# A change to a kernel

A Trainium2 kernel in raw Bass. Each change is traced through the code before it is run; then its result is given, and at the end why.

## The inputs

From the reference program:

~~~python
D_MODEL = 1024
BATCH = 1
SEQ = 512
DEPTH = 2
CHUNK = 64
N_A_LAYERS = DEPTH // 2
N_B_LAYERS = DEPTH - N_A_LAYERS
RWKV_HEAD = 64
RWKV_HEADS = D_MODEL // RWKV_HEAD
DECAY_LORA = 64
A_LORA = 64
GATE_LORA = 160
LNX_EPS = 64e-5
DA_HEAD_DIM = 64
DA_HEADS = D_MODEL // (2 * DA_HEAD_DIM)
DA_V_DIM = 2 * DA_HEAD_DIM
ROPE_DIM = DA_HEAD_DIM // 4
ROPE_THETA = 500000.0
Q_BLOCK = 128
SUBLN_EPS = 1e-5
D_FF = ((8 * D_MODEL + 3 * 256 - 1) // (3 * 256)) * 256
NORM_EPS = 1e-6
MIX_WIDTH = D_MODEL
BRANCH = MIX_WIDTH // 2
GLA_HEADS = 4
GLA_DK = BRANCH // 2 // GLA_HEADS
GLA_DV = BRANCH // GLA_HEADS
GLA_RANK = 16
GLA_TAU = 16.0
GLA_CHUNK = 64
SGU_GROUPS = 4
SGU_CHUNK = 128
SGU_CH = BRANCH // SGU_GROUPS
RET_HEADS = 4
RET_DK = BRANCH // 2 // RET_HEADS
RET_DV = BRANCH // RET_HEADS
RET_CHUNK = 128
ROPE_BASE = 10000.0
POOL_WINDOWS = (2, 4, 8, 16)
POOL_CH = BRANCH // len(POOL_WINDOWS)
DN_ALPHA = (2 * DEPTH) ** 0.25
DN_BETA = (8 * DEPTH) ** -0.25
LN_EPS = 1e-5
def setup_inputs(seed=0):
    out = dict(first_inputs(seed))
    for name, value in second_inputs(seed + 1).items():
        if name != "x":
            out[name + "_2"] = value
    return out
def setup_inputs(seed=0):
    import zlib
    import numpy as np
    out = dict(_drawn_inputs(seed))
    spreads = {}
    factors = {'rw_w1': 3.249,
     'rw_w2': 3.244,
     'rw_lnx_w': 3.751,
     'kv_g': 3.315,
     'k_norm_g': 5.156,
     'da_q_norm_g': 4.976,
     'da_lam_q2': 3.169,
     'da_subln_g': 5.336,
     'l0_b_a_2': 8.0,
     'l0_gla_norm_g_2': 3.67,
     'l0_sgu_ln_g_2': 8.0,
     'l0_sgu_ln_b_2': 31.238,
     'l0_b_s_2': 3.28,
     'l1_ret_norm_g_2': 3.806,
     'l1_pool_scale_2': 8.0,
     'l1_ln_b_2': 2.806}
    for name, (base, spread) in spreads.items():
        noise = np.random.default_rng([zlib.crc32(name.encode()), seed]).standard_normal(out[name].shape)
        drawn = base * np.exp(spread * noise) if base else spread * noise
        out[name] = __import__('jax').numpy.asarray(drawn.astype(out[name].dtype))
    for name, factor in factors.items():
        out[name] = (out[name] * factor).astype(out[name].dtype)
    return out
~~~

## The kernel

This version passes the check below. Parts that the changes do not touch are left out, as marked.

~~~python
from contextlib import ExitStack
import numpy as np
import concourse.bass as bass
from concourse import mybir
F32 = mybir.dt.float32
F32R = mybir.dt.float32r
BF16 = mybir.dt.bfloat16
I32 = mybir.dt.int32
ALU = mybir.AluOpType
ACT = mybir.ActivationFunctionType
AX = mybir.AxisListType
P = 128
S = 512
D = 1024
KT = D // P
# ... lines 16 to 18 left out
HEADS, HN = 16, 64
CH = 64
# ... lines 21 to 23 left out
EXPW = float(np.exp(-0.5))
# ... lines 25 to 37 left out
def host_constants():
# ... lines 39 to 87 left out
    keep = np.ones((P, S), np.float32)
    keep[:, ::CH] = 0.0
# ... lines 90 to 104 left out
    return {"c_main": c, "c_heads": heads, "c_levels": lv.reshape(P, len(CORE_MASKS) * CH), "c_keep": keep,
# ... lines 106 to 118 left out
MU_R, MU_W, MU_K, MU_V, MU_A, MU_G = range(6)
# ... lines 120 to 145 left out
def make_plan():
# ... lines 147 to 149 left out
    pl.product("g1", 1, 1, 1, 8, "A")
# ... lines 151 to 169 left out
X_LAST = ("k", "r", "g1", "v", "o", "gu0", "q", "kv", "ao", "gu1", "ega", "eo", "ogc", "oo")
# ... lines 171 to 184 left out
class Jobs:
    def __init__(self):
# ... lines 187 to 189 left out
        self.before = {}
        self.user = {}
    def add(self, key, banks, eng):
        banks = (banks,) if isinstance(banks, int) else tuple(banks)
        self.n[eng] += 1
        self.info[key] = (banks, eng, len(self.order), self.n[eng])
        self.before[key] = [self.user[b] for b in banks if b in self.user]
        for b in banks:
            self.user[b] = ("job", key)
        self.order.append(key)
    def step(self, name):
        for i in range(PL.count[name]):
            s = PL.first[name] + i
            pair = (2 * (s % 2), 2 * (s % 2) + 1)
            self.before[("step", s)] = [self.user[b] for b in pair if b in self.user]
            for b in pair:
                self.user[b] = ("step", s)
LORA_AT = {9 + j: j for j in range(2 * KT)}
SECOND_AT = {25: (0, 1), 26: (2, 3), 27: (4, 5), 28: (6, 7), 29: (8, 9), 30: (10, 11, 12), 31: (13, 14, 15)}
# ... lines 209 to 216 stand in the diff
    ATT_AT[16 + _t] = (("hinv", _t), ("rot", _t - 1)) if _t else (("hinv", 0),)
ATT_AT[16 + KT] = (("rot", KT - 1),)
EVEN_BESIDE = ("eu", "egb", "ega")
EVEN_AT = {1: (("ks", 0),), 31: (("root", 0),), 32: (("wsT", 0),), 33: (("inv", 0),),
           35: (("gorb", 0), ("gorb", 1)), 36: (("gorb", 2), ("gorb", 3)), 37: (("inv", 1),),
           40: (("srb", 0), ("srb", 1)), 41: (("srb", 2), ("srb", 3)),
           42: (("svT", 0),), 43: (("sg", 0), ("svT", 1)), 44: (("sg", 1), ("svT", 2)),
           45: (("sg", 2), ("svT", 3)), 46: (("sg", 3),)}
ODD_BESIDE = ("op", "ogd", "ogc")
ODD_AT = {0: (("rt", 0),), 1: (("rt", 1),), 3: (("rt", 2),), 4: (("rt", 3),), 8: (("ks", 0),),
          19: (("win", 0),), 22: (("win", 1),), 24: (("win", 2),), 27: (("win", 3),), 38: (("inv", 0),),
          42: (("rrb", 0), ("rrb", 1)), 43: (("rrb", 2), ("rrb", 3))}
for _t in range(TT):
    for _at, _what in ((3, ("ks", _t + 1)), (4, ("gu", 2 * _t)), (5, ("gu", 2 * _t + 1)), (6, ("go", 2 * _t)),
                       (7, ("go", 2 * _t + 1))):
        if _what != ("ks", TT):
            EVEN_AT[5 * _t + _at] = (_what,)
    for _at, _what in ((10, ("ks", _t + 1)), (11, ("ru", _t)), (13, ("ro", _t))):
# ... lines 235 to 269 left out
def make_jobs():
# ... lines 271 to 275 left out
    for n in ("k", "r", "g1", "v"):
# ... lines 277 to 284 left out
    low, high, third, fourth = (0, 1), (2, 3), (4, 5), (6, 7)
    for tt in range(TT + 1):
        for what, n, *lv in core_slots(tt):
            if what == "B" and n == KT:
                j.add(("bonus",), 5, "A")
            elif what == "AtX":
                j.add(("AtX", n), low, "D")
            elif what == "An":
                j.add(("An", n), high, "D")
            elif what == "At":
                j.add(("At", n), fourth, "D")
            elif what == "G":
                j.add(("G", n, *lv), high if lv[1] else low, "D")
            elif what == "T":
                j.add(("T", n, *lv), high if lv[1] else low, "A")
# ... lines 300 to 315 left out
    for k in range(KT):
# ... lines 317 to 319 left out
        if k % 2:
            s = PL.first["g2"] + k // 2
            pr = (2 * (s % 2), 2 * (s % 2) + 1)
            j.before[("step", s)] = [j.user[b] for b in pr if b in j.user]
# ... lines 324 to 413 left out
NDMA = {"g1": 1, "elr": 1}
def raw_count(n):
    return sum(NDMA.get(PL.slots[q][0], 2) for q in range(n % 2, n + 1, 2))
def regions(n, t):
# ... lines 418 to 421 left out
    if name == "g1":
# ... lines 423 to 428 left out
def pieces(r):
    if len(r.shape) == 3:
        return [r[:, k:k + 1, :] for k in range(r.shape[1])]
    return [r[:, c:c + 256] for c in range(0, r.shape[1], 256)]
def build(nc, t, out):
    JB = make_jobs()
    ctx = ExitStack()
    with ctx:
# ... lines 437 to 451 left out
        def sem(name):
            return ctx.enter_context(nc.semaphore(name))
# ... lines 454 to 489 left out
        rf = a_("rf", [P, KT, S])
        af = a_("af", [P, KT, S])
        u0 = a_("u0", [P, KT, S])
# ... lines 493 to 495 left out
        keep = a_("keep", [P, S])
# ... lines 497 to 612 left out
        raw_full = [sem("raw_full0"), sem("raw_full1")]
        hi_ready = sem("hi_ready")
        lo_ready = sem("lo_ready")
        kstep = sem("kstep")
        step_a, step_d = sem("step_a"), sem("step_d")
        job_done = sem("job_done")
        job_a, job_d = sem("job_a"), sem("job_d")
        xf_ready = sem("xf_ready")
        xhi_ready, xlo_ready = sem("xhi_ready"), sem("xlo_ready")
        sq_ready, sq_used = sem("sq_ready"), sem("sq_used")
        heads_ready = sem("heads_ready")
        dve_seq = sem("dve_seq")
        act_seq = sem("act_seq")
        pool_seq = sem("pool_seq")
        mid_f, mid_h, mid_l = sem("mid_f"), sem("mid_h"), sem("mid_l")
        lora_in = [sem("lora_in0"), sem("lora_in1")]
        lora_hi, lora_lo = sem("lora_hi"), sem("lora_lo")
        ring_half, ring_mixed = sem("ring_half"), sem("ring_mixed")
# ... lines 631 to 637 stand in the diff
        ff_raw, ff_prod = sem("ff_raw"), sem("ff_prod")
        kn_f, kn_h, kn_l = sem("kn_f"), sem("kn_h"), sem("kn_l")
        zero_ready = sem("zero_ready")
        level_ready = sem("level_ready")
        f_ready, at_copied = sem("f_ready"), sem("at_copied")
        sy_done = sem("sy_done")
        s_new = sem("s_new")
        sg_h, sg_l = sem("sg_h"), sem("sg_l")
        gn_q, gn_pe, gn_aff = sem("gn_q"), sem("gn_pe"), sem("gn_aff")
        ff_gate, ff_hi, ff_lo = sem("ff_gate"), sem("ff_hi"), sem("ff_lo")
        out_sem = sem("out_sem")
        hn_a, hn_pe = sem("hn_a"), sem("hn_pe")
        rope_in, lam_in = sem("rope_in"), sem("lam_in")
        lam_row, lam_ready = sem("lam_row"), sem("lam_ready")
        sc_max = sem("sc_max")
        pc_ready = sem("pc_ready")
        hn_rot = sem("hn_rot")
        small_in = sem("small_in")
# ... lines 656 to 682 left out
        def wait_banks(eng, key):
            for kind, what in JB.before[key]:
# ... lines 685 to 726 left out
        def _(sp):
            def weight_src(n):
# ... lines 729 to 748 left out
                if name == "g1":
# ... lines 750 to 761 left out
            def fill_ffn(layer):
                n0 = PL.first_slot[f"gu{layer}"]
                src = t["ffn_w_gu"][layer].rearrange("(k p) (g c) -> p k g c", p=P, g=2)
                with sp.Fori(0, FT // 2) as i:
                    for j in range(2):
                        sp.wait_ge(lo_ready, n0 + j - 1 + 2 * i)
                        d3 = wv(weight_raw[(n0 + j) % 2])
                        for g in range(2):
                            sp.dma_start(d3[:, :, P * g:P * g + P],
                                         src[:, :, g, bass.ds(256 * i + 128 * j, 128)]).then_inc(
                                             raw_full[(n0 + j) % 2], 16)
                n0 = PL.first_slot[f"dn{layer}"]
                wd = t["ffn_w_down"][layer].rearrange("(k p) c -> p k c", p=P)
                with sp.Fori(0, 2) as i:
                    for j in range(6):
                        sp.wait_ge(lo_ready, n0 + j - 1 + 6 * i)
                        ks = 8 if j % 3 < 2 else 6
                        for k0, k1 in ((0, 4), (4, ks)):
                            sp.dma_start(wv(weight_raw[(n0 + j) % 2])[:, k0:k1, :],
                                         wd[:, 8 * (j % 3) + k0:8 * (j % 3) + k1,
                                            bass.ds(512 * i + 256 * (j // 3), 256)]
                                         ).then_inc(raw_full[(n0 + j) % 2], 16)
# ... lines 784 to 807 left out
            sp.dma_start(keep[:, :], t["c_keep"]).then_inc(keep_in, 16)
# ... lines 809 to 815 left out
            for name in ("r", "g1", "v"):
# ... lines 817 to 837 left out
            fill_product("oq")
            wait_product(sp, "eo")
            sp.dma_start(posi[:, :], t["positions_2"].to_broadcast([P, S])).then_inc(pos_in, 16)
            sp.dma_start(cret[:, :], t["c_ret"]).then_inc(odd_in, 16)
            sp.dma_start(wpl[:, :, :], t["l1_w_pool_2"].rearrange("g c d -> c g d")).then_inc(odd_in, 16)
            for name in ("ok", "ov", "op", "ogd", "ogc", "oo"):
                fill_product(name)
            for i in range(2):
                for tt in range(TT):
                    c = slice(S * i, S * i + S)
                    wait_job(sp, ("out", tt, i))
                    sp.dma_start(out.rearrange("a (t p) d -> p (a t) d", p=P)[:, tt, c], ost[:, tt, c]
                                 ).then_inc(out_sem, 16)
            sp.wait_ge(out_sem, 16 * 2 * TT)
        @block.gpsimd
        def _(pool):
            seq = [0]
            def link(ins):
# ... lines 856 to 866 stand in the diff
                ins.then_inc(lo_ready, 1)
                if len(parts) > 1:
                    pool.wait_ge(lo_ready, n + 1)
            def low_product(name):
                for i in range(sum(1 for q in PL.slots if q[0] == name)):
                    low(PL.first_slot[name] + i)
            def low_ffn(layer):
# ... lines 874 to 903 stand in the diff
                ins = pool.memset(state[i][:, :, :], 0.0)
            ins.then_inc(zero_ready, 1)
            pool.wait_ge(lvl_in, 16)
            for tt in range(TT):
                wait_job(pool, ("AtX", tt))
                for g in range(2):
                    for slot in range(2):
                        part = TT2[1][:, g, slot, 1, :, :]
                        pool.tensor_tensor(part, part, mask("eye", 4), ALU.add).then_inc(f_ready, 1)
                pool.wait_ge(at_copied, tt + 1)
                for lv in range(2, NLV + 1):
                    if lv >= 3:
                        wait_done(pool, ("G", tt, lv - 2, 1))
                    elif tt:
                        wait_done(pool, ("G", tt - 1, 4, 1))
                    pool.tensor_tensor(whole(Lm[(lv + 1) % 2]), whole(At), mask(f"lv{lv}"),
                                       ALU.mult).then_inc(level_ready, 1)
            low_product("g2")
# ... lines 922 to 938 left out
            link(pool.memset(psh[:, :, 0:PAD], 0.0))
            wait_product(pool, "op")
            for g in range(4):
# ... lines 942 to 944 left out
                for i in range(g + 1):
# ... lines 946 to 949 left out
                    if i < g:
                        link(ins)
                    src = dst
                ins.then_inc(win_p, 1)
                if g in (1, 3):
                    low(PL.first_slot["ogc"] + g // 2)
            low_product("oo")
        @block.scalar
        def _(act):
            seq = [0]
            def link(ins):
                seq[0] += 1
                ins.then_inc(act_seq, 1)
                act.wait_ge(act_seq, seq[0])
            def ffn(layer):
                s0, n0 = PL.first[f"gu{layer}"], PL.first_slot[f"gu{layer}"]
                with act.Fori(0, FT // 2) as i:
                    for j in range(2):
                        high(n0 + j + 1, 32 * i, 16 * i)
# ... lines 969 to 973 left out
                n0 = PL.first_slot[f"dn{layer}"]
                with act.Fori(0, 2) as i:
                    for j in range(6):
                        high(n0 + j + 1, 96 * i, 44 * i)
            def high(n, raw_dyn=0, k_dyn=0):
                act.wait_ge(raw_full[n % 2], 16 * raw_count(n) + raw_dyn)
                if n >= 2:
                    act.wait_ge(kstep, slot_end(n - 2) + k_dyn)
                for r, h in zip(regions(n, weight_raw[n % 2]), regions(n, w_hi[n % 2])):
                    last = act.activation(h, r, ACT.Copy)
                last.then_inc(hi_ready, 1)
            def next_slot(s):
                n = PL.steps[s][1]
                if n + 1 < len(PL.slots) and (s == 0 or PL.steps[s - 1][1] != n):
                    high(n + 1)
# ... lines 989 to 1004 left out
            def mix_first(v, mu, k):
# ... lines 1006 to 1012 left out
                act.activation(mixed_at(k), h_sb[:, k, 1:S + 1], ACT.Copy,
                               scale=omu[:, 8 * mu + k:8 * mu + k + 1]).then_inc(mix_half, 1)
            def mix_high(v, mu, after=None):
                mix_first(v, mu, 0)
                mix_first(v, mu, 1)
                for k in range(KT):
                    if k + 2 < KT:
                        mix_first(v, mu, k + 2)
                    x_high1(v, k)
                    if after is not None:
                        after(k)
            def norm_squares(i, v=None):
# ... lines 1025 to 1037 left out
                act.activation(rt[:, :], bank(6), ACT.Sqrt, bias=cst[:, C_EPS6:C_EPS6 + 1],
                               scale=1.0 / D).then_inc(job_a, 1)
            def plain_last(name, dst, then=None, func=ACT.Copy, tokens=False, parts=None):
                for i in range(PL.count[name]):
                    s = PL.first[name] + i
                    next_slot(s)
# ... lines 1044 to 1057 left out
            def head_scale(src, n, at, key, scale, eps, ready, count, hi):
# ... lines 1059 to 1063 left out
                act.activation(rt[0:16, :], psum[0:16, job_banks(key)[0], :], ACT.Sqrt, bias=cst[0:16, eps:eps + 1],
                               scale=scale).then_inc(job_a, 1)
                act.wait_ge(ready, count)
                act.activation(hi[:, :], rt[0:16, :], ACT.Copy).then_inc(kn_h, 1)
            def layer_norm(n):
                name = ("eo", "oo")[n]
                for i in range(PL.count[name]):
                    next_slot(PL.first[name] + i)
# ... lines 1072 to 1077 left out
                act.activation(rt[:, :], bank(7), ACT.Sqrt, bias=cst[:, C_EPS5:C_EPS5 + 1],
                               scale=1.0 / D).then_inc(job_a, 1)
# ... lines 1080 to 1086 left out
            def odd_angles():
                act.wait_ge(ang_d, 1)
                act.activation(csn[:, 1, :], orw[:, 0, :], ACT.Sin)
                act.activation(csn[:, 0, :], orw[:, 0, :], ACT.Sin, scale=0.5).then_inc(ang_a, 1)
# ... lines 1091 to 1095 left out
            high(0)
            high(1)
# ... lines 1098 to 1103 left out
            def ring_first(j):
# ... lines 1105 to 1109 left out
                act.activation(mixed_at(j), h_sb[:, j % KT, 1:S + 1], ACT.Copy,
                               scale=omu[:, mu:mu + 1]).then_inc(ring_half, 1)
            def ring_high(j):
                if j + 2 < 2 * KT:
                    ring_first(j + 2)
                act.wait_ge(ring_mixed, j + 1)
                if j >= RING:
                    wait_ring_used(act, j - RING)
                act.activation(ring_hi[:, j % RING, :], mixed_at(j), ACT.Copy).then_inc(ring_xh, 1)
            def low_rank(n, func):
                rows, key = halves(n), ("first", n)
                wait_done(act, key)
                act.activation(midf[rows, :], psum[rows, job_banks(key)[0], :], func).then_inc(job_a, 1)
                wait_job(act, key)
                act.activation(mid_hi[rows, :], midf[rows, :], ACT.Copy).then_inc(mid_h, 1)
            def sigmoids(slot):
                for m in SECOND_AT.get(slot, ()):
                    key, k = ("second", m), m % KT
                    wait_done(act, key)
                    act.activation((u0, af)[m // KT][:, k, :], bank(job_banks(key)[0]), ACT.Sigmoid,
                                   bias=pcol(("rw_w0", "rw_a0")[m // KT], k)).then_inc(job_a, 1)
            def keys_out(i):
                s = PL.first["k"] + i
                act.wait_ge(kstep, step_end(s))
                for m in range(2):
                    last = act.activation(kf[:, 2 * i + m, :], bank(step_banks(s)[m]), ACT.Copy)
# ... lines 1136 to 1143 stand in the diff
                               scale=pcol("rw_k_a", k)).then_inc(k_gain, 1)
                act.activation(pchunk[:, k, :], rf[:, k, CH - 1:S:CH], ACT.Exp, scale=-EXPW)
                act.activation(grow[k % 2][:, :], rf[:, k, :], ACT.Exp, scale=EXPW).then_inc(k_grow, 1)
                act.wait_ge(k_grow, k + 1)
                act.activation(rf[:, k, :], rf[:, k, :], ACT.Exp, scale=-EXPW).then_inc(r_decay, 1)
            lora_high(0)
            mix_high(0, MU_K)
# ... lines 1151 to 1169 stand in the diff
            wait_step(act, PL.first["k"] + 3)
            for i in range(4):
                high(5 + i)
                for k in (2 * i, 2 * i + 1):
                    if k >= 2:
# ... lines 1175 to 1187 stand in the diff
            act.activation(sgf[:, 0, :], bank(b[0]), ACT.Sigmoid)
            act.activation(sgf[96:128, 1, :], psum[96:128, b[1], :], ACT.Sigmoid).then_inc(step_a, 1)
            for i in range(4):
                s = PL.first["v"] + i
                if i < 3:
                    next_slot(s)
                act.wait_ge(kstep, step_end(s))
                b = step_banks(s)
                for m in range(2):
                    last = act.activation(vt[:, 2 * m:2 * m + 2, 256 * i:256 * i + 256],
                                          psum[:, b[m], :].rearrange("p (t c) -> p t c", t=2), ACT.Copy)
                last.then_inc(step_a, 1)
            rn = xf[0:16, 1, :]
            act.wait_ge(lvl_in, 16)
            for tt in range(TT + 1):
                for what, n, *lv in core_slots(tt):
                    if what == "B" and n == KT:
                        wait_done(act, ("bonus",))
# ... lines 1206 to 1241 left out
                    elif what == "YS":
                        key = ("Y", n)
                        wait_done(act, key)
                        act.activation(rf[:, :, CH * n:CH * n + CH],
# ... lines 1246 to 1250 left out
            high(PL.first_slot["g2"])
            high(PL.first_slot["g2"] + 1)
            for k in range(KT):
# ... lines 1254 to 1256 left out
                act.activation(pt8[:, k % 2, :], rf[:, k, :], ACT.Square).then_inc(gn_q, 1)
            wait_done(act, ("gvar",))
            act.activation(rn, psum[0:16, 5, :], ACT.Sqrt, bias=cst[0:16, C_EPSL:C_EPSL + 1],
                           scale=1.0 / HN).then_inc(job_a, 1)
            act.wait_ge(kn_f, 2)
            act.activation(gn_hi[:, :], rn, ACT.Copy).then_inc(kn_h, 1)
            for k in range(KT):
# ... lines 1264 to 1266 left out
                act.activation(pt8[:, 2 + k % 2, :], rf[:, k, :], ACT.Identity, bias=pcol("rw_lnx_b", k),
                               scale=pcol("rw_lnx_w", k)).then_inc(gn_aff, 1)
# ... lines 1269 to 1272 left out
            for i in range(4):
                if PL.first_slot["o"] + 1 + i < len(PL.slots):
                    high(PL.first_slot["o"] + 1 + i)
# ... lines 1276 to 1279 left out
            act.activation(col[:, 0:2], psum[:, 7, 0:2], ACT.Exp).then_inc(job_a, 1)
            norm_squares(2, XV["qin"])
            for i in range(PL.count["q"]):
                next_slot(PL.first["q"] + i)
            x_high(XV["kvin"])
            act.wait_ge(xlo_ready, xready(XV["kvin"], KT - 1))
            def att_part(w, n):
                for what, k in ATT_AT.get(n, ()):
# ... lines 1288 to 1295 left out
                    elif what == "root":
                        key = ("hsq", w)
                        wait_done(act, key)
                        act.activation(rth[:, :], psum[0:16, job_banks(key)[0], :], ACT.Sqrt,
                                       bias=cst[0:16, C_EPS6:C_EPS6 + 1], scale=1.0 / HN).then_inc(job_a, 1)
# ... lines 1301 to 1303 left out
            for i in range(PL.count["kk"]):
                next_slot(PL.first["kk"] + i)
# ... lines 1306 to 1308 left out
            for i in range(PL.count["kv"]):
                s = PL.first["kv"] + i
                next_slot(s)
# ... lines 1312 to 1314 left out
                for tt in range(TT):
                    last = act.activation(av[:, tt, 256 * i:256 * i + 256],
                                          psum[:, step_banks(s)[tt // 2], 256 * (tt % 2):256 * (tt % 2) + 256],
                                          ACT.Copy, scale=col[:, 24 + tt:25 + tt])
                last.then_inc(step_a, 1)
            for i in range(-2, HEADS // 2 * TT):
                if i + 2 < HEADS // 2 * TT:
# ... lines 1322 to 1326 left out
                    for sub in range(2):
                        q = 2 * ((i + 2) % 3) + sub
                        ins = act.activation(Pb[:, q, 0:P * (tq + 1)], psum[:, b[sub], 0:P * (tq + 1)], ACT.Exp,
                                             bias=col[:, 4 + q:5 + q], scale=HN ** -0.5,
# ... lines 1331 to 1346 left out
            for i in range(PL.count["ao"]):
                next_slot(PL.first["ao"] + i)
# ... lines 1349 to 1356 left out
            next_slot(s)
# ... lines 1358 to 1362 left out
            link(ins)
            link(act.activation(gw[:, 0:2, :], gw[:, 0:2, :], ACT.Exp, scale=-1.0))
# ... lines 1365 to 1368 left out
            act.activation(gend[:, :, :], gcum[:, :, CH - 1:S:CH], ACT.Exp, scale=1.0 / 16)
            act.activation(gw[:, 0:2, :], gcum[:, :, :], ACT.Exp, scale=1.0 / 16)
            act.activation(gw[:, 2:4, :], gcum[:, :, :], ACT.Exp, scale=-1.0 / 16).then_inc(gl_a, 1)
            plain_last("esv", esv, func=ACT.Gelu_apprx_tanh)
            def even_part(n):
                for what, i in EVEN_AT.get(n, ()):
# ... lines 1375 to 1395 left out
                    elif what == "root":
                        for key, dst in (("gosq", rt[0:16, :]), ("svar", elr[:, :])):
                            wait_done(act, (key,))
                            act.activation(dst, psum[0:16, job_banks((key,))[0], :], ACT.Sqrt,
                                           bias=cst[0:16, C_EPS5:C_EPS5 + 1], scale=1.0 / P).then_inc(job_a, 1)
# ... lines 1401 to 1423 left out
            def odd_part(n):
                for what, i in ODD_AT.get(n, ()):
# ... lines 1426 to 1435 left out
                    elif what == "inv":
                        wait_done(act, ("rvar",))
                        act.activation(rt[0:16, :], psum[0:16, job_banks(("rvar",))[0], :], ACT.Sqrt,
                                       bias=cst[0:16, C_EPS5:C_EPS5 + 1], scale=1.0 / P).then_inc(job_a, 1)
# ... lines 1440 to 1455 left out
        def _(dve):
            seq = [0]
            def link(ins):
                seq[0] += 1
                ins.then_inc(dve_seq, 1)
                dve.wait_ge(dve_seq, seq[0])
            def x_low1(v, k, src=None):
# ... lines 1463 to 1467 left out
                dve.tensor_tensor(X_lo[:, k, :], f, X_hi[:, k, :].bitcast(F32), ALU.subtract).then_inc(xlo_ready, 1)
            def split(v, produce):
                for k in range(KT):
                    if 8 * v + k >= 4:
                        dve.wait_ge(xlo_ready, 8 * v + k - (3 if v < XV["y"] else 1))
                    produce(k, mixed_at(k) if v < XV["y"] else xf[:, k % 2, :]).then_inc(xf_ready, 1)
                    if k:
                        x_low1(v, k - 1)
                x_low1(v, KT - 1)
# ... lines 1477 to 1502 left out
            def ffn(layer):
                s0 = PL.first[f"gu{layer}"]
                with dve.Fori(0, FT // 2) as i:
                    for j in range(2):
# ... lines 1507 to 1515 left out
                        dve.tensor_tensor(hb_lo[:, h1, :], xf[:, j:j + 1, :], hb_hi[:, h1, :].bitcast(F32),
                                          ALU.subtract).then_inc(ff_lo, 1)
# ... lines 1518 to 1528 left out
            def layer_norm(n):
# ... lines 1530 to 1540 left out
                for k in range(KT):
                    dve.tensor_tensor(x[:, k, :], x[:, k, :], rt[:, :], ALU.subtract).then_inc(ln_c, 1)
                wait_job(dve, ("lv", n))
                link(dve.reciprocal(rt[:, :], rt[:, :]))
# ... lines 1545 to 1551 left out
            def head_inverse(key, count, hi, lo):
# ... lines 1553 to 1555 left out
                dve.tensor_tensor(lo[:, :], rt[0:16, :], hi[:, :].bitcast(F32), ALU.subtract).then_inc(kn_l, 1)
# ... lines 1557 to 1560 left out
            link(dve.tensor_scalar(omu[:, :], pv[:, PV["rw_mu"]:PV["rw_mu"] + 48], -1.0, 1.0, ALU.mult, ALU.add))
            link(dve.tensor_scalar(oka[:, :], pv[:, PV["rw_k_a"]:PV["rw_k_a"] + KT], -1.0, 1.0, ALU.mult, ALU.add))
            dve.wait_ge(lam_in, 64)
            l4 = lamr[0:1, :].rearrange("p (a b c) -> p a b c", a=2, b=2)
            link(dve.tensor_tensor(lamp[0:1, :].rearrange("p (a c) -> p a c", a=2), l4[:, :, 0, :], l4[:, :, 1, :],
# ... lines 1566 to 1573 left out
            def mixed(v, mu):
                def produce(k, f):
                    dve.wait_ge(mix_half, 8 * v + k + 1)
                    return dve.scalar_tensor_tensor(out=f, in0=h_sb[:, k, 0:S], scalar=pcol("rw_mu", 8 * mu + k),
                                                    in1=f, op0=ALU.mult, op1=ALU.add)
                return produce
            def mid_low(n, rows):
                dve.wait_ge(mid_h, n)
                dve.tensor_tensor(mid_lo[rows, :], midf[rows, :], mid_hi[rows, :].bitcast(F32),
                                  ALU.subtract).then_inc(mid_l, 1)
            def keys(k):
                wait_step(dve, PL.first["k"] + k // 2)
                dve.wait_ge(w_exp, k + 1)
                for to in (u0, af):
                    if to is af:
                        dve.wait_ge(k_gain, k + 1)
                    dve.scalar_tensor_tensor(out=to[:, k, :], in0=kf[:, k, :], scalar=pcol("rw_k_k", k),
                                             in1=to[:, k, :], op0=ALU.mult, op1=ALU.mult).then_inc(key_d, 1)
                dve.wait_ge(sq_k, k + 1)
                dve.wait_ge(key_d, 5 * k + 2)
                dve.tensor_tensor(kf[:, k, :], kf[:, k, :], mixk[k % 2][:, :], ALU.mult).then_inc(key_d, 1)
                dve.wait_ge(k_grow, k + 1)
                dve.tensor_tensor(af[:, k, :], af[:, k, :], grow[k % 2][:, :], ALU.mult).then_inc(key_d, 1)
                dve.wait_ge(key_d, 5 * k + 3)
                dve.tensor_tensor(kf[:, k, :], kf[:, k, :], grow[k % 2][:, :], ALU.mult).then_inc(key_d, 1)
            def key_norm(k):
                key = ("kinv", k)
                wait_done(dve, key)
                b = bank(job_banks(key)[0])
                dve.wait_ge(key_d, 5 * k + 5)
                dve.scalar_tensor_tensor(out=u0[:, k, :], in0=u0[:, k, :], scalar=-1.0, in1=b, op0=ALU.mult,
                                         op1=ALU.mult)
                dve.tensor_tensor(af[:, k, :], af[:, k, :], b, ALU.mult).then_inc(job_d, 1)
            def receptance(i):
                s = PL.first["r"] + i
                dve.wait_ge(kstep, step_end(s))
                dve.wait_ge(r_decay, 2 * i + 2)
                for m in range(2):
                    ins = dve.tensor_tensor(rf[:, 2 * i + m, :], rf[:, 2 * i + m, :], bank(step_banks(s)[m]), ALU.mult)
                ins.then_inc(step_d, 1)
            def ring_low(j):
                dve.wait_ge(ring_xh, j + 1)
                dve.tensor_tensor(ring_lo[:, j % RING, :], mixed_at(j), ring_hi[:, j % RING, :].bitcast(F32),
# ... lines 1617 to 1623 stand in the diff
                dve.wait_ge(ring_half, j + 1)
                dve.scalar_tensor_tensor(out=f, in0=h_sb[:, j % KT, 0:S], scalar=pcol("rw_mu", mu), in1=f,
                                         op0=ALU.mult, op1=ALU.add).then_inc(ring_mixed, 1)
                if j:
                    ring_low(j - 1)
                if j == 12:
                    mid_low(1, halves(0))
            ring_low(2 * KT - 1)
            def mixed_r(k, f):
                if k == 1:
                    mid_low(2, halves(1))
                if k == 4:
                    dve.wait_ge(keep_in, 16)
                    decay(0)
                if k == 6:
                    decay(1)
                return mixed(1, MU_R)(k, f)
            split(1, mixed_r)
            for k in range(2, KT):
                decay(k)
            for k in range(3):
                keys(k)
            receptance(0)
# ... lines 1647 to 1664 stand in the diff
            dve.wait_ge(lvl_in, 16)
            for tt in range(TT + 1):
                for what, n, *lv in core_slots(tt):
                    if what == "B" and n < KT:
                        if n >= 2:
                            dve.wait_ge(bon_pe, n - 1)
                        dve.scalar_tensor_tensor(out=xf[:, n % 2, :], in0=rf[:, n, :], scalar=pcol("rw_r_k", n),
                                                 in1=kf[:, n, :], op0=ALU.mult, op1=ALU.mult).then_inc(bon_d, 1)
                    elif what in ("AtX", "An"):
                        key = (what, n)
                        wait_done(dve, key)
                        b = job_banks(key)[0]
                        kind = 1 if what == "AtX" else 0
                        for g in range(2):
                            ins = dve.tensor_tensor(TT2[1][:, g, :, kind, :, :], split_k(psum[:, b:b + 2, :], g),
                                                    lvl[:, None, CORE_MASKS.index("four_t" if kind else "four_n"),
                                                        None, :].to_broadcast([P, 2, 4, CH]), ALU.mult)
                        ins.then_inc(job_d, 1)
# ... lines 1683 to 1722 left out
            dve.tensor_tensor(sg_lo[:, 0, :], sgf[:, 0, :], sg_hi[:, 0, :].bitcast(F32), ALU.subtract)
            dve.tensor_tensor(sg_lo[96:128, 1, :], sgf[96:128, 1, :], sg_hi[96:128, 1, :].bitcast(F32), ALU.subtract)
            dve.tensor_tensor(bon_lo[:, :], rt[0:16, :], bon_hi[:, :].bitcast(F32), ALU.subtract).then_inc(sg_l, 1)
            for k in range(KT):
                key = ("gmean", k)
                wait_done(dve, key)
                dve.tensor_tensor(rf[:, k, :], rf[:, k, :], bank(job_banks(key)[0]),
                                  ALU.subtract).then_inc(job_d, 1)
# ... lines 1731 to 1733 left out
            dve.tensor_tensor(gn_lo[:, :], rn, gn_hi[:, :].bitcast(F32), ALU.subtract).then_inc(kn_l, 1)
            v = XV["y"]
            for k in range(KT):
                key = ("grstd", k)
                wait_done(dve, key)
                dve.tensor_tensor(rf[:, k, :], rf[:, k, :], bank(job_banks(key)[0]),
# ... lines 1740 to 1747 left out
                link(dve.tensor_tensor(pt8[:, 2 + k % 2, :], pt8[:, 2 + k % 2, :], pt8[:, 4 + k % 2, :], ALU.add))
# ... lines 1749 to 1765 left out
            link(dve.tensor_tensor(col[:, 2:3], col[:, 1:2], col[:, 0:1], ALU.subtract))
            dve.tensor_scalar(col[:, 3:4], col[:, 2:3], -LAM_INIT, None, ALU.add)
            link(dve.tensor_scalar(col[:, 12:13], pcol("da_subln_g"), 1.0 - LAM_INIT, None, ALU.mult))
# ... lines 1769 to 1776 left out
            split(XV["kvin"], lambda k, f: dve.tensor_scalar(f, x[:, k, :], pcol("kv_g", k), None, ALU.mult))
# ... lines 1778 to 1782 left out
            def att_part(n_, w, src, g, n):
                for what, k in ATT_AT.get(n, ()):
                    key = (what, w, k)
                    if what == "inv":
# ... lines 1787 to 1789 left out
                        dve.tensor_tensor(n_lo[:, :], rth[:, :], n_hi[:, :].bitcast(F32),
                                          ALU.subtract).then_inc(kn_l, 1)
# ... lines 1792 to 1799 left out
            def rotate(n_, src, key, k):
                link(dve.tensor_tensor(tq2[:, 0, :], src[:, k, :], rope[:, 0, :], ALU.mult))
# ... lines 1802 to 1814 left out
            for i in range(-2, n_i):
                if i >= 0:
# ... lines 1817 to 1819 left out
                    link(dve.reciprocal(col[:, 16 + q:18 + q], col[:, 16 + q:18 + q]))
                    dve.tensor_scalar(Pb[:, q, 0:N], Pb[:, q, 0:N], col[:, 16 + q:17 + q], None, ALU.mult)
                    link(dve.tensor_tensor(col[:, 17 + q:18 + q], col[:, 17 + q:18 + q], col[:, 3:4], ALU.mult))
# ... lines 1823 to 1825 left out
                if i + 2 < n_i:
# ... lines 1827 to 1830 left out
                    link(dve.memset(psum[0:64, b:b + 2, N - CH:N], -1e30))
                    link(dve.tensor_reduce(col[:, 14:16], psum[:, b:b + 2, 0:N], AX.X, ALU.max))
# ... lines 1833 to 1852 left out
            for m in range(2):
# ... lines 1854 to 1859 left out
                link(dve.tensor_tensor(gw[:, 2 + m, :], gw[:, 2 + m, :], gw[:, m, :], ALU.subtract))
# ... lines 1861 to 1869 left out
            def even_part(n):
                for what, i in EVEN_AT.get(n, ()):
# ... lines 1872 to 1897 left out
                    elif what == "smean":
                        dve.tensor_tensor(esv[:, i, :], esv[:, i, :], ps, ALU.subtract).then_inc(job_d, 1)
                    elif what == "inv":
# ... lines 1901 to 1904 left out
                        dve.tensor_tensor(en_lo[:, :], root, en_hi[:, :].bitcast(F32), ALU.subtract).then_inc(kn_l, 1)
# ... lines 1906 to 1935 left out
            link(dve.tensor_copy(orw[:, 0, :], posi[:, :]))
            link(dve.tensor_scalar(orw[:, 0, :], orw[:, 0, :], cst[:, C_INVF:C_INVF + 1], None, ALU.mult))
            link(dve.tensor_scalar(orw[:, 1, :], orw[:, 0, :], 1.0 / (2.0 * np.pi), None, ALU.mult))
            link(dve.tensor_scalar(orw[:, 1, :], orw[:, 1, :], ROUND, None, ALU.add))
            link(dve.tensor_scalar(orw[:, 1, :], orw[:, 1, :], -ROUND, None, ALU.add))
            for part in TWO_PI:
                link(dve.scalar_tensor_tensor(out=orw[:, 0, :], in0=orw[:, 1, :], scalar=-part, in1=orw[:, 0, :],
# ... lines 1943 to 1945 left out
            link(dve.tensor_tensor(csn[:, 0, :], csn[:, 0, :], csn[:, 0, :], ALU.mult))
            link(dve.tensor_scalar(csn[:, 0, :], csn[:, 0, :], -2.0, 1.0, ALU.mult, ALU.add))
# ... lines 1948 to 1950 left out
            def odd_part(n):
                for what, i in ODD_AT.get(n, ()):
# ... lines 1953 to 1956 left out
                    if what == "rt":
                        dve.tensor_tensor(orw[:, 1, :], ps, csn[:, 1, :], ALU.mult).then_inc(job_d, 1)
                        link(dve.tensor_tensor(orw[:, 0, :], oqk[:, i, :], csn[:, 0, :], ALU.mult))
                        ins = dve.tensor_tensor(oqk[:, i, :], orw[:, 0, :], orw[:, 1, :], ALU.add)
                        if i < 2:
                            link(ins)
# ... lines 1963 to 1994 left out
                    elif what == "win":
# ... lines 1996 to 1998 left out
                        dve.scalar_tensor_tensor(out=omix[:, 4 + i, 16:S], in0=src[:, 16:S], scalar=1.0 / w,
                                                 in1=opp[:, i, PAD + 16:PAD + S], op0=ALU.mult, op1=ALU.subtract)
                        if i:
                            dve.wait_ge(win_d, i)
                        link(dve.tensor_tensor(pool16[:, :], src[:, 0:16],
                                               cst[:, C_CNT + 16 * i:C_CNT + 16 * i + 16], ALU.mult))
                        dve.tensor_tensor(omix[:, 4 + i, 0:16], pool16[:, :], opp[:, i, PAD:PAD + 16],
                                          ALU.subtract).then_inc(win_d, 1)
# ... lines 2007 to 2010 left out
                    elif what == "rmean":
                        dve.tensor_tensor(omix[:, i, :], omix[:, i, :], ps, ALU.subtract).then_inc(job_d, 1)
# ... lines 2013 to 2033 left out
        def _(pe):
# ... lines 2035 to 2048 left out
            def features(s, v=None, xh=None, xl=None, m_count=2, cols=None, dyn=0, check=True,
# ... lines 2050 to 2055 left out
                for k in range(ks):
# ... lines 2057 to 2059 left out
                    if k % 8 == 0:
                        pe.wait_ge(lo_ready, n + 1 + dyn)
# ... lines 2062 to 2071 left out
            def ffn(layer):
                s0, v = PL.first[f"gu{layer}"], XV[f"ffn{layer}"]
                with pe.Fori(0, FT // 2) as i:
                    for j in range(2):
                        pe.wait_ge(step_d, PL.taken[s0 + j][1] - 2 + 2 * i)
                        features(s0 + j, v if j == 0 else None, dyn=2 * i, check=False)
                s0 = PL.first[f"dn{layer}"]
                with pe.Fori(0, 2) as i:
                    for j in range(2):
                        pe.wait_ge(step_d, PL.taken[s0 + j][1] - 2 + 2 * i)
                        features(s0 + j, None, hb_hi, hb_lo, dyn=6 * i, check=False,
# ... lines 2083 to 2128 left out
            def beside(name, i):
                def part(k):
# ... lines 2131 to 2140 left out
                    if key in HEAD_INV_AT:
                        n = HEAD_INV_AT[key]
# ... lines 2143 to 2146 left out
                return part
            def low_rank(i):
                def part(k):
# ... lines 2150 to 2171 left out
                return part
# ... lines 2173 to 2176 left out
            features(PL.first["g1"], XV["xg"], cols=(slice(0, 128), slice(32, 160)))
# ... lines 2178 to 2195 left out
            for tt in range(TT + 1):
                for what, n, *lv in core_slots(tt):
# ... lines 2198 to 2205 left out
                    elif what == "AtX":
                        pairs("AtX", n, af, u0, lambda q, r: q ^ r)
                    elif what == "An":
                        pairs("An", n, u0, af, lambda q, r: r)
                    elif what == "At":
                        pairs("At", n, af, u0, lambda q, r: r)
                    elif what == "Ak":
                        pairs("Ak", n, kf, u0, lambda q, r: r)
                    elif what == "Rb":
                        pairs("Rb", n, af, rf, lambda q, r: 1 - r)
                    elif what == "Rk":
                        pairs("Rk", n, kf, rf, lambda q, r: r)
# ... lines 2218 to 2272 left out
                    elif what == "X":
# ... lines 2274 to 2279 left out
                        def read(q, k):
                            pe.matmul(psum[halves(q), y, CH * k:CH * k + CH], old[halves(q), k, :], rf[halves(q), k, ck],
                                      start=k == 0, stop=False, skip_group_check=True)
                        def give(q, k):
                            return pe.matmul(psum[halves(q), b, CH * k:CH * k + CH], u0[halves(q), k, ck],
# ... lines 2285 to 2341 left out
            for k in range(KT):
                b = begin(("gmean", k))
                pe.matmul(bank(b), c_("blkmean"), rf[:, k, :], start=True, stop=True).then_inc(job_done, 1)
# ... lines 2345 to 2657 left out
~~~

## The check

Each version is built for the chip and then run in the instruction-level simulator with its race detector on. The run must end, and the outputs must be finite and agree with the reference within bounds. A version can fail by a data race, a semaphore race, a deadlock, NaN or inf, wrong values, a read of memory that it has not written, or a refusal by the build. The simulator fills memory that was never written with NaN and refuses most reads of bytes that still belong to an earlier tile.

## Change 1, to the kernel above

~~~diff
--- before.py
+++ after.py
@@ -209,8 +209,8 @@
 RING = 3
 HEAD_SUM_AT = {("r", 0, 5): 0, ("r", 1, 0): 1, ("r", 1, 3): 2, ("r", 1, 7): 3, ("r", 2, 2): 4, ("r", 2, 5): 5,
                ("r", 3, 1): 6, ("r", 3, 4): 7}
-HEAD_INV_AT = {("v", 0, 2): 0, ("v", 0, 4): 1, ("v", 0, 6): 2, ("v", 1, 0): 3, ("v", 1, 2): 4, ("v", 1, 4): 5,
-               ("v", 1, 6): 6, ("v", 2, 0): 7}
+HEAD_INV_AT = {("v", 1, 0): 0, ("v", 1, 2): 1, ("v", 1, 4): 2, ("v", 1, 6): 3, ("v", 2, 0): 4, ("v", 2, 2): 5,
+               ("v", 2, 4): 6, ("v", 2, 6): 7}
 ATT_AT = {9: (("root", 0),), 10: (("inv", 0),)}
 for _t in range(KT):
     ATT_AT[1 + _t] = (("sq", _t),)
@@ -631,7 +631,7 @@
         ring_xh, ring_xl, ring_used = sem("ring_xh"), sem("ring_xl"), sem("ring_used")
         h_ready, mix_half = sem("h_ready"), sem("mix_half")
         sq_k, sq_k_used = sem("sq_k"), sem("sq_k_used")
-        w_sum, w_before, w_exp = sem("w_sum"), sem("w_before"), sem("w_exp")
+        w_sum, w_exp = sem("w_sum"), sem("w_exp")
         k_gain, k_grow, r_decay = sem("k_gain"), sem("k_grow"), sem("r_decay")
         key_d, bon_d, bon_pe = sem("key_d"), sem("bon_d"), sem("bon_pe")
         rt_ready = sem("rt_ready")
@@ -856,11 +856,11 @@
                 seq[0] += 1
                 ins.then_inc(pool_seq, 1)
                 pool.wait_ge(pool_seq, seq[0])
-            def low(n, dyn=0):
+            def low(n, dyn=0, cut=True):
                 pool.wait_ge(hi_ready, n + 1 + dyn)
                 parts = list(zip(regions(n, weight_raw[n % 2]), regions(n, w_hi[n % 2]), regions(n, w_lo[n % 2])))
                 for i, part in enumerate(parts):
-                    for r, h, l in zip(*(pieces(q) for q in part)):
+                    for r, h, l in zip(*(pieces(q) for q in part)) if cut else (part,):
                         ins = pool.tensor_tensor(l, r, h.bitcast(F32), ALU.subtract)
                     if i < len(parts) - 1:
                         link(ins)
@@ -874,30 +874,20 @@
                 n0 = PL.first_slot[f"gu{layer}"]
                 with pool.Fori(0, FT // 2) as i:
                     for j in range(2):
-                        low(n0 + j, 2 * i)
+                        low(n0 + j, 2 * i, cut=False)
                 n0 = PL.first_slot[f"dn{layer}"]
                 with pool.Fori(0, 2) as i:
                     for j in range(6):
-                        low(n0 + j, 6 * i)
-            def before(k):
-                pool.wait_ge(w_sum, k + 1)
-                pool.tensor_tensor(u0[:, k, :], rf[:, k, :], u0[:, k, :], ALU.subtract).then_inc(w_before, 1)
+                        low(n0 + j, 6 * i, cut=False)
             low(0)
             low(1)
             for i, (r, h, l) in enumerate(((first_raw[:, :, :], first_hi[:, :, :], first_lo[:, :, :]),
                                            (second_raw[:, :], second_hi[:, :], second_lo[:, :]))):
                 pool.wait_ge(lora_hi, i + 1)
                 pool.tensor_tensor(l, r, h.bitcast(F32), ALU.subtract).then_inc(lora_lo, 1)
-            for n in range(2, 5):
+            for n in range(2, 4):
                 low(n)
-            for k in range(4):
-                before(k)
-            low(5)
-            for k in range(4, KT):
-                before(k)
-            low(6)
-            low(7)
-            for name in ("g1", "v"):
+            for name in ("r", "g1", "v"):
                 low_product(name)
             pool.wait_ge(kstep, step_end(PL.first["v"] + 3))
             for i in range(2):
@@ -1136,8 +1126,10 @@
                 last.then_inc(step_a, 1)
             def key_tile(k):
                 act.activation(sgf[:, k % 2, :], kf[:, k, :], ACT.Square, scale=pcol("rw_k_k", k)).then_inc(sq_k, 1)
-                act.wait_ge(w_before, k + 1)
-                act.activation(u0[:, k, :], u0[:, k, :], ACT.Exp, scale=-EXPW).then_inc(w_exp, 1)
+                act.wait_ge(w_sum, k + 1)
+                act.activation(u0[:, k, :].rearrange("p (n c) -> p n c", c=CH)[:, :, 1:CH],
+                               rf[:, k, :].rearrange("p (n c) -> p n c", c=CH)[:, :, 0:CH - 1], ACT.Exp,
+                               scale=-EXPW).then_inc(w_exp, 1)
                 if k >= 2:
                     act.wait_ge(key_d, 5 * (k - 2) + 5)
                 act.activation(mixk[k % 2][:, :], af[:, k, :], ACT.Identity, bias=oka[:, k:k + 1],
@@ -1151,19 +1143,20 @@
             lora_high(1)
             ring_first(0)
             ring_first(1)
+            for j in range(2):
+                ring_high(j)
             keys_out(0)
             high(2)
-            for j in range(7):
+            for j in range(2, 9):
                 ring_high(j)
             keys_out(1)
             high(3)
-            for j in range(7, 15):
+            for j in range(9, 16):
                 ring_high(j)
                 if j == 10:
                     low_rank(0, ACT.Tanh)
             keys_out(2)
             high(4)
-            ring_high(15)
             low_rank(1, ACT.Copy)
             mix_high(1, MU_R, lambda k: sigmoids(25 + k))
             keys_out(3)
@@ -1175,13 +1168,14 @@
                         act.wait_ge(sq_k_used, k - 1)
                     key_tile(k)
             mix_high(2, MU_G)
+            high(9)
             wait_done(act, ("ksq",))
             act.activation(sgf[0:16, 0, :], psum[0:16, 4, :], ACT.Sqrt).then_inc(job_a, 1)
+            mix_high(3, MU_V)
             act.wait_ge(kn_f, 1)
+            act.wait_ge(key_d, 5 * KT)
             act.activation(kn_hi[:, :], sgf[0:16, 0, :], ACT.Copy).then_inc(kn_h, 1)
             s = PL.first["g1"]
-            next_slot(s)
-            mix_high(3, MU_V)
             act.wait_ge(kn_l, 1)
             act.wait_ge(kstep, step_end(s))
             b = step_banks(s)
@@ -1617,7 +1611,8 @@
                                   ALU.subtract).then_inc(ring_xl, 1)
             def decay(k):
                 wait_job(dve, ("second", k if k < 2 else 2 * KT - 1))
-                dve.tensor_tensor_scan(rf[:, k, :], keep[:, :], u0[:, k, :], 0.0, ALU.mult, ALU.add).then_inc(w_sum, 1)
+                link(dve.tensor_tensor_scan(rf[:, k, :], keep[:, :], u0[:, k, :], 0.0, ALU.mult, ALU.add))
+                dve.memset(u0[:, k, 0:S:CH], 1.0).then_inc(w_sum, 1)
             split(0, mixed(0, MU_K))
             for j in range(2 * KT):
                 f, mu = mixed_at(j), 8 * (MU_W, MU_A)[j // KT] + j % KT
@@ -1647,18 +1642,18 @@
             for k in range(3, 6):
                 keys(k)
             receptance(1)
-            keys(6)
-            keys(7)
             receptance(2)
             split(2, mixed(2, MU_G))
+            receptance(3)
             wait_job(dve, ("ksq",))
             kn = sgf[0:16, 0, :]
             link(dve.tensor_scalar(kn, kn, 1e-12, None, ALU.max))
             dve.reciprocal(kn, kn).then_inc(kn_f, 1)
+            split(3, mixed(3, MU_V))
+            keys(6)
+            keys(7)
             dve.wait_ge(kn_h, 1)
             dve.tensor_tensor(kn_lo[:, :], kn, kn_hi[:, :].bitcast(F32), ALU.subtract).then_inc(kn_l, 1)
-            receptance(3)
-            split(3, mixed(3, MU_V))
             for k in range(KT):
                 key_norm(k)
             rn = xf[0:16, 1, :]
~~~

### Trace

**Step 1. Inventory.**
- `HEAD_INV_AT`: kinv 0..7 move from v steps 0-2 to v steps 1-2.
- Semaphore `w_before` goes.
- Pool `low` gains `cut`, and FFN calls pass False. `before(k)` is removed, and the low calls become 0, 1, 2, 3, then products r, g1, v.
- ACT `key_tile`: exp now reads `rf` shifted by one column and writes columns 1..63 of each 64-column chunk of `u0`.
- ACT ring order: 0-1, `keys_out(0)`, 2-8, `keys_out(1)`, 9-15, `keys_out(2)`.
- ACT: `high(9)` replaces `next_slot(s)`, `mix_high(3)` comes before `kn_f`, and there is a new wait `key_d >= 5 * KT`.
- DVE `decay`: a linked scan, then a strided memset of `u0` that carries `w_sum`.
- DVE: `receptance(3)` is earlier; `keys(6)` and `keys(7)` come after `split(3)`.

**Step 2. Values of the shifted exp.** The old operand was `rf - u0`, the inclusive scan minus its own term. `keep` is 0 at columns 0, 64, ..., 448, so the scan restarts there. Column 0 of a chunk gave exp(0) = 1; column c gave exp of rf[c-1]. The new code writes 1.0 through `u0[:, k, 0:S:CH]` (8 columns) and 8 x 63 = 504 columns from `[:, :, 0:CH - 1]`. The total is 512, each once, with equal shapes [128, 8, 63]. The numbers agree up to rounding.

**Step 3. Can the memset overtake the scan that reads the same `u0`?** `link` waits for the scan through `dve_seq` before the memset issues. `w_sum` rises on the memset, hence after both. ACT waits `w_sum >= k + 1`, and DVE `keys(k)` waits `w_exp >= k + 1`. The memset is fp32 in SBUF, 8 elements per partition, which is legal.

**Step 4. `rf` overwritten too soon?** In `key_tile(k)` the in-place exp of `rf` follows `act.wait_ge(k_grow, k + 1)`, set by a later ACT instruction than the shifted read. The Trainium skill's PSUM page calls the ScalarE queue strict FIFO, so the earlier read precedes the grow completion. Pool no longer reads `rf`, so the lost `w_before` wait protects nothing.

**Step 5. Pool slots.** Old order was 0..4, 5, 6, 7, then g1 and v, so r holds 4..7, g1 is 8 and v is 9..12. The new order low(2), low(3), r, g1, v yields 0..12 once each. Each waits `hi_ready >= n + 1`. With `cut=False` the iterable is `(part,)`, a single (r, h, l) triple; `ins` is defined and `lo_ready` still rises once. ACT already takes the same whole regions in one instruction.

**Step 6. Ring schedule: can ACT and PE block each other?** `LORA_AT` puts ring j at position 9+j, eight positions per k step, and RING is 3.
- Rings 0, 1 need no reuse wait. Their `ring_mixed` comes from DVE after `split(0)`, fed by the already issued `mix_high(0)`.
- Ring 8 waits for ring 5, position 14, in step 1. Slot 1 is ready. `keys_out(1)` needs position 15, ring 6, already issued.
- Ring 9 waits for ring 6, position 15. Ring 15 waits for ring 12, position 21, in step 2, whose slot came from `high(2)` and whose banks (0,1) were freed by `keys_out(0)`.
- `keys_out(2)` needs ring 14, position 23: issued.
- `low_rank(0)` after ring 10 needs rings 0-7, position 16. DVE's `mid_low(1, ...)` at j=12 first needs `ring_xh` 12, given by ring 11 after `low_rank(0)`. There is no cycle.
- `low_rank(1)` needs position 24, in step 3; `high(3)` and `keys_out(1)` precede it.

**Step 7. `high(9)`.** It waits for `slot_end(7)`, the end of r step 3, and the raw data of slot 9, which needs low(7). r step 3 uses banks (2,3), released by `receptance(1)`. Its last head sum needs `key_tile(7)`, already issued. The next high is 10 from v's loop, so `hi_ready` stays in order.

**Step 8. Late `keys(6)` and `keys(7)`.** `key_tile(7)` waits `key_d >= 30`, which `keys(5)` reaches before `receptance(1)`. `receptance(3)` waits `r_decay >= 8`, from `key_tile(7)`, with no need of `keys(6)`. `mixk` and `grow` of tiles 6 and 7 must survive two splits. No later printed ACT line writes them before `kn_hi`. Their placement is left out; the new `key_d >= 40` wait covers `kn_hi` if it overlays them, and `kn_lo` follows `kn_h`.

**Step 9. Cycle around kn?** DVE reaches `split(3)` after the ksq job, whose ACT sqrt is issued before `mix_high(3)`. That `mix_high` may need PE to leave g1's X; g1 (step 8) needs slot 8 and banks (0,1), released by `receptance(2)`. Both finish; DVE then runs keys 6 and 7, `key_d` reaches 40, ACT writes `kn_hi`, and DVE writes `kn_lo` and `kn_l`. PE could still be in v step 0, which has banks (2,3) from `receptance(3)` and slot 9.

**Step 10. kinv at v step 1.** Step 10 takes banks (0,1) after ACT's g1 sigmoids, which wait for `kn_l`. `kinv` 0 then finds kn ready. DVE is in `key_norm`, which drains them in order 0..7. v step 2 needs v step 0's copy, after `high(10)`, which waits for g1 and for the raw data of slot 10. The last kinv is at (v,2,6), before v step 3, so Pool's wait on v step 3 still covers every DVE key write. The kinv banks and the body of `beside` are left out, but (v,1,even) and (v,2,0) were positions before.

**Step 11. `sgf` row reuse.** The sqrt writes `sgf[0:16, 0, :]` after ksq. g1's sigmoids overwrite it only after `act.wait_ge(kn_l, 1)`, and DVE's `kn_lo` is the final kn reader. During `keys(6)` and `keys(7)` nothing writes `sgf`: their squares were written by ACT and read by the head sums already. Counts of `step_d` (receptance 0..3) and `job_d` keep their order.

**Step 12. Weighing.** No printed line leads to a failure. The riskiest new access is the split ownership of `u0`: memset heads by DVE, the other columns by ACT. It closes with `link` on the scan and `act.wait_ge(w_sum, k + 1)`. The remaining doubt is unseen overlays of `mixk` and `grow`, partly answered by `act.wait_ge(key_d, 5 * KT)`. The forecast is a pass.

Verdict before the run: it passes the check (chance of passing: 82 in 100).

### Result

The version passed the check. It also gave the right result on a Trainium2 chip.

## Why change 1 passed

A near version read memory that it had not written, or went out of bounds:

~~~text
RuntimeError: Attempt to read data for sbuf tensor grow0_90 (id: 47) accessed memory that's potentially conflicting with
  - kn_hi_88 (line 447, 
~~~

From that version to this one:

~~~diff
--- before.py
+++ after.py
@@ -1174,4 +1174,5 @@
             mix_high(3, MU_V)
             act.wait_ge(kn_f, 1)
+            act.wait_ge(key_d, 5 * KT)
             act.activation(kn_hi[:, :], sgf[0:16, 0, :], ACT.Copy).then_inc(kn_h, 1)
             s = PL.first["g1"]
@@ -1650,8 +1651,8 @@
             dve.reciprocal(kn, kn).then_inc(kn_f, 1)
             split(3, mixed(3, MU_V))
+            keys(6)
+            keys(7)
             dve.wait_ge(kn_h, 1)
             dve.tensor_tensor(kn_lo[:, :], kn, kn_hi[:, :].bitcast(F32), ALU.subtract).then_inc(kn_l, 1)
-            keys(6)
-            keys(7)
             for k in range(KT):
                 key_norm(k)
~~~

The easiest place to break was moving `keys(6)` and `keys(7)` behind the kn work. The near version's message says `grow0` potentially conflicts with `kn_hi`. There, ACT wrote `kn_hi` after only `kn_f`, and DVE passed `dve.wait_ge(kn_h, 1)` before `keys(6)`. `keys(6)` reads `grow[k % 2]`, which is `grow[0]`, so by then those bytes had certainly been rewritten. The message names both tensors; that the reader was `keys(6)` is likely.

The rule comes from the code and the message: storage that is shared may be rewritten only after its last reader. Each `keys` call adds 5 to `key_d`, so `act.wait_ge(key_d, 5 * KT)`, that is 40, holds `kn_hi` until `keys(7)` has completed.

The DVE move is needed as well. With the calls still behind `kn_h`, DVE would stand at 30, ACT would want 40, and neither could go on (not run). In the passing kernel before the change both `keys` calls preceded the reciprocal that raises `kn_f`, and `act.wait_ge(kn_f, 1)` gave the protection.

The `u0` rewrite also holds: the linked scan precedes the memset, and `w_sum` rises only on the memset.

The trace in hindsight. The forecast was right. Step 8 decided it: it named the overlay of `kn_hi` with `mixk` or `grow` as a possibility and closed it with `key_d >= 40`. Step 9 then showed that `keys(6)` and `keys(7)` reach 40 without `kn_h`. The message settles the overlay with `grow0`; an overlay with `mixk` stays unshown.

Step 10 is false in "Pool's wait on v step 3 still covers every DVE key write": `key_norm(7)` writes after the kinv 7 matmul, and the printed wait on `kstep` does not cover that DVE write. The wait does cover the `keys` calls, through `kn_l`. The kinv banks in step 10 rested on left-out lines.

To carry over. When a reader is moved later past a write to another named buffer, check whether the two share storage, then check both that the writer waits for the reader's final count and that the reader can reach that count without the writer.
